# A change to a kernel

A Trainium2 kernel in raw Bass. Each change is traced through the code before it is run; then its result is given, and at the end why.

## The inputs

From the reference program:

~~~python
D_MODEL = 1024
BATCH = 1
SEQ = 256
DEPTH = 2
N_MIXERS = 2
MIX_WIDTH = 2 * D_MODEL
EPS = 1e-6
MEM_LEN = 256
MEM_HEADS = 4
MEM_WIDTH = MIX_WIDTH // 4
MEM_HEAD_DIM = MEM_WIDTH // MEM_HEADS
SSD_HEAD_DIM = 64
SSD_INNER = MIX_WIDTH - MEM_WIDTH
SSD_HEADS = SSD_INNER // SSD_HEAD_DIM
SSD_GROUPS = 4
SSD_HEADS_PER_GROUP = SSD_HEADS // SSD_GROUPS
SSD_STATE = 128
SSD_CONV = 4
SSD_CHUNK = 128
SSD_CONV_DIM = SSD_INNER + 2 * SSD_GROUPS * SSD_STATE
SSD_IN = SSD_INNER + SSD_CONV_DIM + SSD_HEADS + MEM_WIDTH
SB_HEAD_DIM = 128
SB_WIDTH = MIX_WIDTH - MEM_WIDTH
SB_HEADS = SB_WIDTH // SB_HEAD_DIM
SB_BLOCK = 128
SB_IN = 3 * SB_WIDTH + MEM_WIDTH
FFN_HIDDEN = ((-(-8 * D_MODEL // 3) + 255) // 256) * 256
N_SSD_LAYERS = (DEPTH + 1) // 2
N_SB_LAYERS = DEPTH // 2
kernel_name = "hybrid_ssd_stickbreak_memxattn_trunk"
~~~

The reference program's inputs, by name, type and shape:

~~~text
x: float32 [1, 256, 1024]
mem: float32 [1, 256, 1024]
mix_norm_g: float32 [2, 1024]
ffn_norm_g: float32 [2, 1024]
mem_norm_g: float32 [1024]
mem_w_kv: float32 [2, 1024, 1024]
mem_q_norm_g: float32 [2, 128]
mem_k_norm_g: float32 [2, 128]
ssd_w_in: float32 [1, 1024, 4632]
ssd_conv_w: float32 [1, 4, 2560]
ssd_conv_b: float32 [1, 2560]
ssd_dt_bias: float32 [1, 24]
ssd_a_log: float32 [1, 24]
ssd_d: float32 [1, 24]
ssd_norm_g: float32 [1, 1536]
ssd_w_out: float32 [1, 2048, 1024]
sb_w_in: float32 [1, 1024, 5120]
sb_q_norm_g: float32 [1, 128]
sb_k_norm_g: float32 [1, 128]
sb_w_out: float32 [1, 2048, 1024]
ffn_w_gate_up: float32 [2, 1024, 5632]
ffn_w_down: float32 [2, 2816, 1024]
~~~

## The kernel

This version passes the check below. Parts that the changes do not touch are left out, as marked.

~~~python
from contextlib import ExitStack
import concourse.bass as bass
from concourse import mybir
P = 128
SEQ, D, MEM = 256, 1024, 256
TOK = SEQ // P
KT = D // P
MIX = 2 * D
MEM_W = MIX // 4
MEM_HEADS = 4
INNER = MIX - MEM_W
GROUPS, STATE, HP = 4, 128, 64
HEADS = INNER // HP
HPG = HEADS // GROUPS
GW = INNER // GROUPS
CONV = 4
CONV_DIM = INNER + 2 * GROUPS * STATE
SB_HEADS = INNER // P
FFN = ((-(-8 * D // 3) + 255) // 256) * 256
EPS = 1e-6
FT = CONV_DIM // P
MT = MIX // P
HT = FFN // P
SCALE = float(P) ** -0.5
RING = 4
COLS = 512
UNIT_KT = 4
QM0 = INNER + CONV_DIM
DTQ = (HEADS + MEM_W) // 2
XB = INNER
IN0 = [("dtq0", QM0, DTQ), ("dtq1", QM0 + DTQ, DTQ),
       ("B", XB + INNER, COLS), ("C", XB + INNER + COLS, COLS),
       ("xs0", XB, COLS), ("xs1", XB + COLS, COLS), ("xs2", XB + 2 * COLS, COLS),
       ("km0", 0, COLS), ("vm0", MEM_W, COLS), ("km1", 0, COLS), ("vm1", MEM_W, COLS),
       ("z0", 0, COLS), ("z1", COLS, COLS), ("z2", 2 * COLS, COLS)]
IN1 = [("qm1", 3 * INNER, COLS)] + [(f"k{j}", INNER + j * COLS, COLS) for j in range(3)] + \
      [b for j in range(3) for b in ((f"q{j}", j * COLS, COLS), (f"v{j}", 2 * INNER + j * COLS, COLS))]
FFN_BLOCKS = FFN // 256
OUT0_ROWS = [12, 0, 14, 2, 4, 6, 8, 10]
OUT1_ROWS = [12, 14, 0, 2, 4, 6, 8, 10]
DOWN_ROWS = list(range(0, HT, 2))
# ... lines 42 to 49 left out
UNITS = U_DOWN1 + len(DOWN_ROWS)
U_SEG = 17
# ... lines 52 to 59 left out
GC = [(g, c) for g in range(GROUPS) for c in range(TOK)]
HEAD_NORMS = ["qm0", "km0", "km1", "qm1", "k0", "k1", "k2", "q0", "q1", "q2"]
PLAN = {u: [] for u in range(-1, UNITS)}
def _plan():
    def at(u, *steps):
        PLAN[u] += steps
    def block_end(name):
        names = [n for n, _, _ in IN0]
        if name in names:
            return U_IN0 + 2 * names.index(name) + 1
        return U_IN1 + 2 * [n for n, _, _ in IN1].index(name) + 1
    def input_transposes(u, p):
        at(u, *[("xT", p, t, h) for t in range(TOK) for h in range(2)])
    at(-1, ("par", 0))
    input_transposes(-1, 0)
    at(1, ("par", 1))
    at(2, ("dt",))
    at(5, ("cs",))
    at(6, ("memnorm",))
    at(8, ("csT",))
    at(5, ("hT", "qm0", 0), ("hT", "qm0", 1))
    for i, u in enumerate((6, 8, 10, 12, 14)):
        for h in range(2):
            at(u + h, ("xb", i, h))
            if i >= 3:
                continue
            at(u + h + 1, ("silu", i, h))
        if i == 0:
            at(7, ("memT", 0, 0), ("memT", 0, 1))
        elif i == 1:
# ... lines 90 to 108 left out
    def memory_attention(l, u_scores, u_p, u_o):
        for u, (hp, t) in zip(u_scores, [(0, 0), (0, 1), (1, 0), (1, 1)]):
            at(u, ("sc", l, hp, t))
            at(u + 1, ("pn", l, hp, t))
        for hp in range(2):
            at(u_p[2 * hp], ("pT", l, 2 * hp))
            at(u_p[2 * hp + 1], ("pT", l, 2 * hp + 1))
            at(u_o[hp], ("mo", l, hp))
        for steps in PLAN.values():
            if ("mo", l, 0) in steps and ("pT", l, 2) in steps:
                assert steps.index(("mo", l, 0)) < steps.index(("pT", l, 2))
# ... lines 120 to 148 left out
NO_BANK = ("gate", "silu", "seg", "segm", "pn", "dt", "memnorm", "sps", "zd", "hn")
EARLY, MIDDLE = ("seg", "pn", "zd", "sps", "hn"), ("segm",)
USES = {s: i for i, s in enumerate(s for u in sorted(PLAN) for s in PLAN[u] if s[0] not in NO_BANK)}
NAT = {"qm0": ("hT", "qm0", 1), "B": ("xb", 0, 1), "C": ("xb", 1, 1), "xs0": ("xb", 2, 1),
       "xs1": ("xb", 3, 1), "xs2": ("xb", 4, 1), "km0": ("hT", "km0", 1), "km1": ("hT", "km1", 1)}
NAT.update({n: ("hT", n, 1) for n in ("qm1", "k0", "k1", "k2", "q0", "q1", "q2")})
NAT_ORDER = list(NAT)
assert HEAD_NORMS == [n for n in NAT_ORDER if n[0] in "kq"]
CONV_TILES = [12, 16, 0, 4, 8]
def trunk(nc, x, mem, mix_norm_g, ffn_norm_g, mem_norm_g, mem_w_kv, mem_q_norm_g, mem_k_norm_g,
          ssd_w_in, ssd_conv_w, ssd_conv_b, ssd_dt_bias, ssd_a_log, ssd_d, ssd_norm_g, ssd_w_out,
          sb_w_in, sb_q_norm_g, sb_k_norm_g, sb_w_out, ffn_w_gate_up, ffn_w_down, out):
    F, R, I32 = mybir.dt.float32, mybir.dt.float32r, mybir.dt.int32
    ACT, ALU, AX = mybir.ActivationFunctionType, mybir.AluOpType, mybir.AxisListType
    ctx = ExitStack()
    with ctx:
        def sb(name, shape, dt=F):
            return ctx.enter_context(nc.sbuf_tensor(name, shape, dt))
        def under(specs):
            guards = [nc.sbuf_tensor(*s) for s in specs]
            made = [g.__enter__() for g in guards]
            for g in reversed(guards):
                g.__exit__(None, None, None)
            return made
        UW = UNIT_KT * COLS
        raw = under([(f"raw{i}", [P, UW], F) for i in range(RING)])
        lo = [sb(f"lo{i}", [P, UW], R) for i in range(RING)]
        hi = [sb(f"hi{i}", [P, UW], R) for i in range(RING)]
        aT_hi = sb("aT_hi", [P, KT, SEQ], R)
        aT_lo = sb("aT_lo", [P, KT, SEQ], R)
# ... lines 179 to 181 left out
        hg2 = sb("hg", [P, 2, 4, P])
        hg = [hg2[:, i] for i in range(2)]
# ... lines 184 to 187 left out
        ones = sb("ones", [P, P])
        tgt_r, ones_r = sb("tgt_r", [P, P], R), sb("ones_r", [P, P], R)
        ROWS_A, ROWS_B = 80 + 20 + 8, 16 + 12 + 6
        vrow = sb("vrow", [P, 3, P])
        vcol = sb("vcol", [P, ROWS_A + ROWS_B + 16])
# ... lines 193 to 196 left out
        def cols(n):
            taken[0] += n
            return small[:, taken[0] - n:taken[0]]
        bias_b, alog_b, d_b = cols(HEADS), cols(HEADS), cols(HEADS)
        dtv, dta, dt = cols(2 * HEADS), cols(2 * HEADS), cols(2 * HEADS)
        da, cs, ecs, dte = cols(2 * HEADS), cols(2 * HEADS), cols(HEADS), cols(HEADS)
# ... lines 203 to 225 left out
        mT_hi = sb("mT_hi", [P, KT, SEQ], R)
        mT_lo = sb("mT_lo", [P, KT, SEQ], R)
# ... lines 228 to 237 left out
        def qmT(l, h):
            return qmT0[:, h:h + 2, :] if l == 0 else hg[h // 2].rearrange("p (a b) t -> p a (b t)", a=2)
        acc = [[ctx.enter_context(nc.psum_tensor(f"acc{i}{j}", [P, COLS], F)) for j in range(2)]
               for i in range(2)]
        bank = [ctx.enter_context(nc.psum_tensor(f"bank{i}", [P, COLS], F)) for i in range(4)]
        cs_rows = nc.dram_tensor("cs_rows", (TOK * GROUPS, HPG * P), F, kind="Internal").ap()
        sems = {}
        def S(name):
            if name not in sems:
                sems[name] = ctx.enter_context(nc.semaphore(name))
            return sems[name]
        raw_landed = [S(f"raw_landed{i}") for i in range(RING)]
        hi_ready, lo_ready, unit_used = S("hi_ready"), S("lo_ready"), S("unit_used")
        acc_done = S("acc_done")
        acc_free = [S(f"acc_free{i}") for i in range(2)]
        bank_full = [S(f"bank_full{i}") for i in range(4)]
        bank_read = [S(f"bank_read{i}") for i in range(4)]
        def col_unit(w, c0, width, half):
            rows = w[half * UNIT_KT * P:(half + 1) * UNIT_KT * P, c0:c0 + width]
            return rows.rearrange("(t p) n -> p t n", p=P)
        def gate_up_unit(l, j, half):
            return [col_unit(ffn_w_gate_up[l], g * FFN + j * 256, 256, half) for g in range(2)]
        def row_unit(w, kt):
            return w[kt * P:(kt + 2) * P, :].rearrange("(t p) n -> p t n", p=P)
        SRC = []
        for name, c0, width in IN0:
# ... lines 264 to 272 left out
        LANDED = []
        for u, (src, _) in enumerate(SRC):
            LANDED.append((LANDED[u - RING] if u >= RING else 0) + 16 * (2 if isinstance(src, list) else 1))
        ENDS = {}
        for i, (name, _, width) in enumerate(IN0):
            ENDS[U_IN0 + 2 * i + 1] = ("block", A_IN0 + i, name, width)
        for i, (name, _, width) in enumerate(IN1):
# ... lines 280 to 286 left out
        for u in sorted(ENDS):
            kind, a = ENDS[u][:2]
            done_before[a] = total
            total += 3 if kind == "rows" else 1
        def wait_acc(eng, u, j, rows_j=None):
            kind, a = ENDS[u][:2]
            if j == (3 if kind == "rows" else 1):
                eng.wait_ge(unit_used, u + 1)
            else:
                eng.wait_ge(acc_done, done_before[a] + j + 1)
        ROWS_AT = [A_OUT0, A_DOWN0, A_OUT1, A_DOWN1]
        MODE = {}
# ... lines 299 to 307 left out
        def wait_acc_read(eng, a, j):
            eng.wait_ge(acc_free[a % 2], col_free[a] - TOK + j + 1)
        def T(step):
            return bank[USES[step] % 4]
        def wait_full(eng, step):
            eng.wait_ge(bank_full[USES[step] % 4], USES[step] // 4 + 1)
        def wait_read(eng, step):
            eng.wait_ge(bank_read[USES[step] % 4], USES[step] // 4 + 1)
        def filled(step, ins):
            ins.then_inc(bank_full[USES[step] % 4], 1)
        def read(step, ins):
            ins.then_inc(bank_read[USES[step] % 4], 1)
        BLOCK_ACC = {n: A_IN0 + i for i, (n, _, _) in enumerate(IN0)}
        BLOCK_ACC.update({n: A_IN1 + i for i, (n, _, _) in enumerate(IN1)})
        def natb(name):
            return nat[NAT_ORDER.index(name) % 2]
        def each(ap, n):
            return ap.unsqueeze(2).broadcast_to([P, ap.shape[1], n])
        def whole(ap, k):
            return ap.unsqueeze(1).broadcast_to([P, k, ap.shape[1]])
        def heads_of(c, g, n=HPG, first=0):
            at = c * HEADS + g * HPG + first
            return slice(at, at + n)
        def conv_w(j, ft):
            return vcol[:, j * FT + ft:j * FT + ft + 1]
        def conv_b(ft):
            return vcol[:, 80 + ft:81 + ft]
        MIX_G = ROWS_A + ROWS_B
        XT_GAIN = [MIX_G, ROWS_A, MIX_G + KT, ROWS_A + KT, 100]
        NORM_G = ROWS_A + 16
        MQ, MK, SQ_, SK_ = ROWS_A + 28, ROWS_A + 30, ROWS_A + 32, ROWS_A + 33
        def xt_index(step):
            if step[0] == "memT":
                return 4 + 2 * step[1] + step[2]
            _, p, t, h = step
            return (0 if p == 0 else 4 + 4 * p) + 2 * t + h
        def weights(h):
            c = slice(0, SEQ) if h % 2 == 0 else slice(SEQ, SEQ + P)
            return lsb[:, h // 2 % 2 * 2:h // 2 % 2 * 2 + 2, c]
        SC_ORDER = [(l, hp, t) for l in range(2) for hp in range(2) for t in range(TOK)]
        block = ctx.enter_context(nc.Block())
        @block.sync
        def _(sp):
            def x_in(t):
                for h in range(2):
                    c = slice(h * COLS, (h + 1) * COLS)
                    sp.dma_start(xr[:, t, c], x[0, t * P:(t + 1) * P, c]).then_inc(S(f"x_landed{t}{h}"), 16)
            def cs_out():
                wait_read(sp, ("csT",))
                sp.dma_start(cs_rows.rearrange("k (h t) -> (k h) t", h=HPG),
                             vrow[0:TOK * HEADS, 2, :]).then_inc(S("cs_rows_written"), 16)
            def decays_in(i):
                g, c = GC[i]
                sp.wait_ge(S("cs_rows_written"), 16)
                if i >= 3:
                    wait_full(sp, ("yd", *GC[i - 3]))
                k = c * GROUPS + g
                sp.dma_start(segs[i % 3].rearrange("p h t -> p (h t)"),
                             cs_rows[k:k + 1, :].broadcast_to([P, HPG * P])).then_inc(S(f"decays_landed{i % 3}"), 16)
            for u in range(UNITS):
                if u in (0, 2):
                    x_in(u // 2)
                if u == RING + 3:
                    for t in range(TOK):
                        sp.dma_start(memn[:, t, :], mem[0, t * P:(t + 1) * P, :]).then_inc(S("mem_landed"), 16)
                src, n = SRC[u]
                if u >= RING:
                    sp.wait_ge(unit_used, u - RING + 1)
                srcs = src if isinstance(src, list) else [src]
                dst = raw[u % RING][:, 0:n].rearrange("p (t g n) -> p t g n", t=srcs[0].shape[1], g=len(srcs))
                for g, part in enumerate(srcs):
                    sp.dma_start(dst[:, :, g, :], part).then_inc(raw_landed[u % RING], 16)
                if u == 8 + RING:
                    cs_out()
# ... lines 382 to 384 left out
        def _(pool):
            nc.gpsimd.memset(ones[:], 1.0).then_inc(S("ones_made"), 1)
            pool.wait_ge(S("ones_made"), 1)
            for m, op, cm, step in ((ident, ALU.is_equal, 1, -1), (tle, ALU.is_ge, -1, 1),
# ... lines 389 to 431 left out
            def diag_mask(v):
                return nc.gpsimd.tensor_tensor(v, v, whole(tlt[:], 2), ALU.mult)
# ... lines 434 to 452 left out
        def _(act):
            made = [0]
            def link(ins):
                made[0] += 1
                ins.then_inc(S("act_seq"), 1)
                act.wait_ge(S("act_seq"), made[0])
            def f(out_, in_, func=ACT.Copy, **k):
                return nc.scalar.activation(out_, in_, func, **k)
            act.dma_start(vrow[0:16, 2, :], mix_norm_g.rearrange("l (f p) -> (l f) p", p=P)).then_inc(S("gain_landed"), 16)
            act.preload_act_table_set("natural_log_exp_and_others")
            split_at = [0]
            def split_to(u):
                while split_at[0] < min(u, UNITS):
                    v = split_at[0]
                    n = SRC[v][1]
                    act.wait_ge(raw_landed[v % RING], LANDED[v])
                    f(hi[v % RING][:, 0:n], raw[v % RING][:, 0:n]).then_inc(hi_ready, 1)
                    split_at[0] += 1
            ssq_sums = [0]
            def sum_squares(p, src):
                i = ssq_sums[0]
                for t in range(TOK):
                    f(sq[:], src[:, t, :], ACT.Square, accum_out=ssq_x[:, t:t + 1]).then_inc(S("x_ssq"), 1)
                    act.wait_ge(S("x_ssq"), TOK * i + t + 1)
                ssq_sums[0] += 1
            def end_block(u, a, name, width):
                rs = rstd_x[4 if name[1:2] == "m" and name[0] in "kv" else (0 if u < U_OUT0 else 2)]
                if name == "dtq0":
                    act.wait_ge(S("rstd"), 1)
                if name == "km0":
                    act.wait_ge(S("rstd"), 2)
                if name == "qm1":
                    act.wait_ge(S("rstd"), 4)
                if name in NAT_ORDER and NAT_ORDER.index(name) >= 2:
                    wait_full(act, NAT[NAT_ORDER[NAT_ORDER.index(name) - 2]])
                for t in range(TOK):
                    wait_acc(act, u, t)
                    ps, r = acc[a % 2][t], rs[:, t:t + 1]
                    if name == "dtq0":
                        link(f(dtv[:, t * HEADS:(t + 1) * HEADS], ps[:, 0:HEADS], scale=r))
                        last = f(natb("qm0")[:, t, 0:width - HEADS], ps[:, HEADS:width], scale=r)
                    elif name == "dtq1":
                        last = f(natb("qm0")[:, t, DTQ - HEADS:MEM_W], ps[:, 0:width], scale=r)
                    elif name[0] == "z":
                        j = int(name[1])
                        last = f(zs[:, t, j * COLS:(j + 1) * COLS], ps[:], ACT.Silu if j else ACT.Copy, scale=r)
                    elif name[:2] == "vm":
                        last = f(vm[int(name[2])][:, t, :], ps[:], scale=r)
                    elif name[0] == "v":
                        j = int(name[1])
                        last = f(vn[:, t, j * COLS:(j + 1) * COLS], ps[:], scale=r)
                    else:
                        last = f(natb(name)[:, t, :], ps[:], scale=r)
                    last.then_inc(acc_free[a % 2], 1)
                name = "qm0" if name == "dtq1" else name
                if name in HEAD_NORMS:
                    i = HEAD_NORMS.index(name)
                    wait_acc_read(act, a, 1)
                    wait_acc_read(act, a - 1, 1)
                    if i:
                        act.wait_ge(S("nat_normed"), i)
                    f(sq[:], natb(name)[:].rearrange("p t n -> p (t n)"), ACT.Square).then_inc(S("squares"), 1)
            def dt_scan():
                act.wait_ge(S("dt_biased"), 1)
                link(f(dta, dtv, ACT.Abs))
                link(f(dta, dta, ACT.Exp, scale=-1.0))
                f(dta, dta, ACT.Ln, bias=1.0).then_inc(S("dt_log"), 1)
                act.wait_ge(S("head_vectors_landed"), 48)
                f(alog_b, alog_b, ACT.Exp).then_inc(S("dt_log"), 1)
            def step_xT(step):
                i = xt_index(step)
                mem_ = step[0] == "memT"
                t, h = step[-2:]
                dst = (mT_hi if mem_ else aT_hi)[:, 4 * h:4 * h + 4, t * P:(t + 1) * P]
                act.wait_ge(S("hg"), i + 1)
                f(dst, hg[i % 2]).then_inc(S("aT_hi"), 1)
            def conv_first(i, h):
                step, n = ("xb", i, h), 2 * i + h
                ft = CONV_TILES[i] + 2 * h
                wait_full(act, step)
                if n >= 2:
                    act.wait_ge(S("conv_silu"), n - 1)
                for q in range(2):
                    last = f(conv[n % 2][:, q, :], T(step)[:, q * SEQ:(q + 1) * SEQ], ACT.Identity,
                             scale=conv_w(3, ft + q), bias=conv_b(ft + q))
                last.then_inc(S("conv_first"), 1)
            def conv_silu(i, h):
                wait_read(act, ("xb", i, h))
                if i >= 3 and h == 0:
                    wait_full(act, ("xsn", i - 3, 1))
                dst = bcT[:, 4 * i + 2 * h:4 * i + 2 * h + 2, :] if i < 2 else xsT[:, 2 * h:2 * h + 2, :]
                f(dst, conv[h][:], ACT.Silu).then_inc(S("conv_silu"), 1)
            def steps(step):
                kind = step[0]
                if kind in ("xT", "memT"):
# ... lines 548 to 666 left out
                    wait_full(act, step)
                    f(oT_hi1[:, step[1], :], T(step)[:, 0:SEQ]).then_inc(S("O_hi"), 1)
            for u in range(-1, UNITS):
                if ("xT", 0, 0, 0) in PLAN[u] or u in ENDS and ENDS[u][0] == "rows":
                    if u == UNITS - 1:
                        break
                    for t in range(TOK):
                        if u >= 0:
                            split_to(u + 2 + t)
                        for step in PLAN[u]:
                            if step[0] == "xT" and step[2] == t:
                                steps(step)
                        if u < 0:
                            split_to(u + 3 + t)
                    split_to(u + 4)
                    if u == -1:
                        for t in range(TOK):
                            for h in range(2):
# ... lines 685 to 722 left out
        def _(dve):
            made = [0]
            def link(ins):
                made[0] += 1
                ins.then_inc(S("dve_seq"), 1)
                dve.wait_ge(S("dve_seq"), made[0])
            v = nc.vector
            split_at = [0]
            def split_to(u):
                while split_at[0] < min(u, UNITS):
                    w = split_at[0]
                    n = SRC[w][1]
                    dve.wait_ge(hi_ready, w + 1)
                    v.tensor_tensor(lo[w % RING][:, 0:n], raw[w % RING][:, 0:n],
                                    hi[w % RING][:, 0:n].bitcast(F), ALU.subtract).then_inc(lo_ready, 1)
                    split_at[0] += 1
            def rsqrt(dst, ssq, n, count, done, nth):
                a, h, t = v8[:, 0:n], h8[:, 0:n], t8[:, 0:n]
                link(v.tensor_scalar(a, ssq, 1.0 / count, EPS, ALU.mult, ALU.add))
                link(v.tensor_scalar(t.bitcast(I32), a.bitcast(I32), 1, None, ALU.logical_shift_right))
                link(v.tensor_scalar(h, a, -0.5, None, ALU.mult))
                link(v.tensor_scalar(dst.bitcast(I32), t.bitcast(I32), -1.0, float(0x5f3759df), ALU.mult, ALU.add))
                for i in range(3):
                    link(v.tensor_tensor(t, dst, dst, ALU.mult))
                    link(v.tensor_tensor(t, t, h, ALU.mult))
                    last = v.scalar_tensor_tensor(dst, t, 1.5, dst, ALU.add, ALU.mult)
                    if i < 2:
                        link(last)
                last.then_inc(done, 1)
                dve.wait_ge(done, nth)
            def row_norm(p, i):
                dve.wait_ge(S("x_ssq"), TOK * i)
                rsqrt(rstd_x[p], ssq_x, 2, D, S("rstd"), i)
            def input_tile(first):
                halves = [first[:-1] + (h,) for h in range(2)]
                mem_, t = first[0] == "memT", first[-2]
                for h, step in enumerate(halves):
                    g0 = XT_GAIN[4 if mem_ else step[1]] + 4 * h
                    wait_full(dve, step)
                    v.tensor_tensor(hg[h], T(step)[:].rearrange("p (k t) -> p k t", k=4),
                                    each(vcol[:, g0:g0 + 4], P), ALU.mult).then_inc(S("hg"), 1)
                for h, step in enumerate(halves):
                    sl = (slice(None), slice(4 * h, 4 * h + 4), slice(t * P, (t + 1) * P))
                    dve.wait_ge(S("aT_hi"), xt_index(step) + 1)
                    read(step, v.tensor_tensor((mT_lo if mem_ else aT_lo)[sl], hg[h],
                                               (mT_hi if mem_ else aT_hi)[sl].bitcast(F), ALU.subtract))
            def steps(step):
                kind = step[0]
                if kind == "par" and step[1] == 0:
# ... lines 772 to 784 left out
                elif kind == "dt":
                    dve.wait_ge(S("head_vectors_landed"), 48)
                    for t in range(TOK):
                        wait_acc_read(dve, BLOCK_ACC["dtq0"], t)
                    b2 = dtv.rearrange("p (t h) -> p t h", t=TOK)
                    v.tensor_tensor(b2, b2, whole(bias_b, TOK), ALU.add).then_inc(S("dt_biased"), 1)
# ... lines 791 to 930 left out
                elif kind == "sps":
                    dve.wait_ge(S("sp_hi"), step[1] // 2 + 1)
                    v.tensor_tensor(sp_parts[1][:], spb[:], sp_parts[0][:].bitcast(F),
                                    ALU.subtract).then_inc(S("sp_lo"), 1)
                elif kind == "O":
                    h = step[1]
# ... lines 937 to 939 left out
            def head_norm(name):
                i = HEAD_NORMS.index(name)
                dve.wait_ge(S("squares"), i + 1)
                link(v.reduce_sum(ssq8, sq[:].rearrange("p (h n) -> p h n", n=P), axis=AX.X))
                rsqrt(r8, ssq8, 8, P, S("head_rstd"), i + 1)
                b = natb(name)[:].rearrange("p t (h n) -> p (t h) n", n=P)
                v.tensor_tensor(b, b, each(r8, P), ALU.mult).then_inc(S("nat_normed"), 1)
            for u in range(-1, UNITS):
                rows = u in ENDS and ENDS[u][0] == "rows"
                if u == -1 or rows:
                    if u == -1:
                        steps(("par", 0))
                    i = ENDS[u][2] + 1 if rows else 0
                    if rows:
                        split_to(u + 2)
                    for t in range(TOK):
                        for h in range(2 if rows else 0):
                            wait_acc(dve, u, 2 * t + h)
                            xs_ = xr[:, t, h * COLS:(h + 1) * COLS]
                            v.tensor_tensor(xs_, acc[(ENDS[u][1] + t) % 2][h][:], xs_,
                                            ALU.add).then_inc(S("x_added"), 1)
                        if rows:
                            split_to(u + 2 + t)
                        if u < UNITS - 1:
                            input_tile(("xT", i, t, 0))
                        if not rows:
                            split_to(u + 3 + t)
                    if u < UNITS - 1:
                        split_to(u + 4)
                        row_norm(i, i + 2 if i else 1)
                    continue
                for step in PLAN[u]:
                    if step[0] in EARLY:
# ... lines 973 to 977 left out
                if u in ENDS:
                    kind, a = ENDS[u][:2]
                    name = ENDS[u][2]
                    if kind == "ffn":
# ... lines 982 to 985 left out
                        for t in range(TOK):
                            dve.wait_ge(S("gate_silu"), TOK * n + t + 1)
                            v.scalar_tensor_tensor(un[:, j % 2, t, :], acc[a % 2][t][:, 256:512],
                                                   rstd_x[2 * l + 1][:, t:t + 1], sg[:, j % 2, t, :],
                                                   ALU.mult, ALU.mult).then_inc(acc_free[a % 2], 1)
                for step in PLAN[u]:
                    if step[0] not in EARLY + MIDDLE:
                        steps(step)
        @block.tensor
        def _(pe):
            mm = nc.tensor.matmul
            def begin(step):
                i = USES[step]
                if i >= 4:
                    pe.wait_ge(bank_read[i % 4], i // 4)
                return bank[i % 4]
            def tr(dst, src):
                return nc.tensor.transpose(dst, src, ident[:])
            def products(ps, stat_hi, stat_lo, mov_hi, mov_lo, first, last):
                mm(ps, stat_hi, mov_lo, start=first, stop=False)
                mm(ps, stat_hi, mov_hi, start=False, stop=False)
                return mm(ps, stat_lo, mov_hi, start=False, stop=last)
            def wait_acc_free(a, j):
                b = a - 2
                if b < 0:
                    return
                if b in MODE:
                    _, i, t = MODE[b]
                    pe.wait_ge(S("x_added"), 4 * i + 2 * t + j + 1)
                else:
                    wait_acc_read(pe, b, j)
            def col_products(u, a, half, t, width, act_hi, act_lo):
                s = u % RING
                pe.wait_ge(lo_ready, u + 1)
                if half == 0:
                    wait_acc_free(a, t)
                for k in range(UNIT_KT):
                    kt = half * UNIT_KT + k
                    tt, w = slice(t * P, (t + 1) * P), slice(k * width, (k + 1) * width)
                    last = products(acc[a % 2][t][:, 0:width], act_hi[:, kt, tt], act_lo[:, kt, tt],
                                    hi[s][:, w], lo[s][:, w], kt == 0, kt == KT - 1)
                return last
            def row_products(u, a, kt0, t, first, final, act_hi, act_lo):
                s = u % RING
                pe.wait_ge(lo_ready, u + 1)
                for h in range(2):
                    if first:
                        wait_acc_free(a + t, h)
                    for k in range(2):
                        tt, w = slice(t * P, (t + 1) * P), slice(k * D + h * COLS, k * D + (h + 1) * COLS)
                        last = products(acc[(a + t) % 2][h][:], act_hi[:, kt0 + k, tt], act_lo[:, kt0 + k, tt],
                                        hi[s][:, w], lo[s][:, w], first and k == 0, final and k == 1)
                    if final and (t, h) != (1, 1):
                        last.then_inc(acc_done, 1)
                return last
            def steps(step):
                kind = step[0]
                if kind in NO_BANK:
# ... lines 1044 to 1191 left out
            def wait_acc_read_all(a):
                for t in range(TOK):
                    wait_acc_read(pe, a, t)
            def inputs_ready(p, t):
                for h in range(2):
                    wait_read(pe, ("memT", t, h) if p == 4 else ("xT", p, t, h))
            def column_phase(u0, a0, p, widths, memory=()):
                for i, width in enumerate(widths):
                    u, a = u0 + 2 * i, a0 + i
                    operand = (mT_hi, mT_lo) if i in memory else (aT_hi, aT_lo)
                    if i == 0:
                        inputs_ready(p, 0)
                        col_products(u, a, 0, 0, width, *operand)
                        for h in range(2):
                            steps(("xT", p, 1, h))
                        col_products(u + 1, a, 1, 0, width, *operand).then_inc(acc_done, 1)
                        inputs_ready(p, 1)
                        col_products(u, a, 0, 1, width, *operand).then_inc(unit_used, 1)
                        for step in PLAN[u]:
                            steps(step)
                        col_products(u + 1, a, 1, 1, width, *operand).then_inc(unit_used, 1)
                        for step in PLAN[u + 1]:
                            steps(step)
                        continue
                    if memory and i == min(memory):
                        for t in range(TOK):
                            inputs_ready(4, t)
                    for half in range(2):
                        last = col_products(u + half, a, half, 0, width, *operand)
                        if half == 1:
                            last.then_inc(acc_done, 1)
                        col_products(u + half, a, half, 1, width, *operand).then_inc(unit_used, 1)
                        for step in PLAN[u + half]:
                            steps(step)
            def row_phase(u0, a0, p, rows, needs, act_hi, act_lo):
                def part(i, t):
                    return row_products(u0 + i, a0, rows[i], t, i == 0, i == len(rows) - 1, act_hi, act_lo)
                n = len(rows)
                for i in range(n - 2):
                    for step in needs(rows[i]):
                        wait_read(pe, step)
                    part(i, 0)
                    part(i, 1).then_inc(unit_used, 1)
                    for step in PLAN[u0 + i]:
                        steps(step)
                for i in (n - 2, n - 1):
                    for step in needs(rows[i]):
                        wait_read(pe, step)
                    part(i, 0)
                part(n - 2, 1).then_inc(unit_used, 1)
                for h in range(2 if p else 0):
                    steps(("xT", p, 0, h))
                part(n - 1, 1).then_inc(unit_used, 1)
            def keep_warm(n):
                for _ in range(n):
                    mm(bank[3][:, 0:P], ones[:], ones[:], start=True, stop=True)
            pe.wait_ge(S("ones_made"), 1)
            keep_warm(7)
            for step in PLAN[-1]:
                if step[:1] + step[2:3] != ("xT", 1):
                    steps(step)
            keep_warm(10)
            column_phase(U_IN0, A_IN0, 0, [b[2] for b in IN0], [i for i, b in enumerate(IN0) if b[0][1:2] == "m"])
            row_phase(U_OUT0, A_OUT0, 1, OUT0_ROWS,
                      lambda kt: [("mo", 0, (kt - 12) // 2)] if kt >= 12 else [("yT", kt // 2)], oT_hi0, oT_lo0)
# ... lines 1257 to 1264 left out
_INS = ["x", "mem", "mix_norm_g", "ffn_norm_g", "mem_norm_g", "mem_w_kv", "mem_q_norm_g", "mem_k_norm_g",
        "ssd_w_in", "ssd_conv_w", "ssd_conv_b", "ssd_dt_bias", "ssd_a_log", "ssd_d", "ssd_norm_g", "ssd_w_out",
        "sb_w_in", "sb_q_norm_g", "sb_k_norm_g", "sb_w_out", "ffn_w_gate_up", "ffn_w_down"]
def kernel(**inputs):
# ... lines 1269 to 1273 left out
    for name in _INS:
        a = np.ascontiguousarray(inputs[name])
        arrays[f"in_{name}"] = a
        args.append(nc.dram_tensor(f"in_{name}", a.shape, mybir.dt.from_np(a.dtype), kind="ExternalInput").ap())
    out = nc.dram_tensor("out", (1, SEQ, D), mybir.dt.float32, kind="ExternalOutput").ap()
# ... lines 1279 to 1281 left out
~~~

## The check

Each version is built for the chip and then run in the instruction-level simulator with its race detector on. The run must end, and the outputs must be finite and agree with the reference within bounds. A version can fail by a data race, a semaphore race, a deadlock, NaN or inf, wrong values, a read of memory that it has not written, or a refusal by the build. The simulator fills memory that was never written with NaN and refuses most reads of bytes that still belong to an earlier tile.

## Change 1, to the kernel above

~~~diff
--- before.py
+++ after.py
@@ -28,8 +28,8 @@
 QM0 = INNER + CONV_DIM
 DTQ = (HEADS + MEM_W) // 2
 XB = INNER
-IN0 = [("dtq0", QM0, DTQ), ("dtq1", QM0 + DTQ, DTQ),
-       ("B", XB + INNER, COLS), ("C", XB + INNER + COLS, COLS),
+IN0 = [("B", XB + INNER, COLS), ("dtq0", QM0, DTQ), ("dtq1", QM0 + DTQ, DTQ),
+       ("C", XB + INNER + COLS, COLS),
        ("xs0", XB, COLS), ("xs1", XB + COLS, COLS), ("xs2", XB + 2 * COLS, COLS),
        ("km0", 0, COLS), ("vm0", MEM_W, COLS), ("km1", 0, COLS), ("vm1", MEM_W, COLS),
        ("z0", 0, COLS), ("z1", COLS, COLS), ("z2", 2 * COLS, COLS)]
@@ -73,17 +73,16 @@
     at(-1, ("par", 0))
     input_transposes(-1, 0)
     at(1, ("par", 1))
-    at(2, ("dt",))
-    at(5, ("cs",))
-    at(6, ("memnorm",))
+    at(4, ("dt",))
+    at(6, ("cs",))
+    at(7, ("hT", "qm0", 0), ("hT", "qm0", 1), ("memnorm",))
     at(8, ("csT",))
-    at(5, ("hT", "qm0", 0), ("hT", "qm0", 1))
-    for i, u in enumerate((6, 8, 10, 12, 14)):
+    for i, u in enumerate((2, 8, 10, 12, 14)):
         for h in range(2):
             at(u + h, ("xb", i, h))
             if i >= 3:
                 continue
-            at(u + h + 1, ("silu", i, h))
+            at((u if i else 6) + h + 1, ("silu", i, h))
         if i == 0:
             at(7, ("memT", 0, 0), ("memT", 0, 1))
         elif i == 1:
@@ -149,7 +148,7 @@
 NO_BANK = ("gate", "silu", "seg", "segm", "pn", "dt", "memnorm", "sps", "zd", "hn")
 EARLY, MIDDLE = ("seg", "pn", "zd", "sps", "hn"), ("segm",)
 USES = {s: i for i, s in enumerate(s for u in sorted(PLAN) for s in PLAN[u] if s[0] not in NO_BANK)}
-NAT = {"qm0": ("hT", "qm0", 1), "B": ("xb", 0, 1), "C": ("xb", 1, 1), "xs0": ("xb", 2, 1),
+NAT = {"B": ("xb", 0, 1), "qm0": ("hT", "qm0", 1), "C": ("xb", 1, 1), "xs0": ("xb", 2, 1),
        "xs1": ("xb", 3, 1), "xs2": ("xb", 4, 1), "km0": ("hT", "km0", 1), "km1": ("hT", "km1", 1)}
 NAT.update({n: ("hT", n, 1) for n in ("qm1", "k0", "k1", "k2", "q0", "q1", "q2")})
 NAT_ORDER = list(NAT)
@@ -273,6 +272,17 @@
         LANDED = []
         for u, (src, _) in enumerate(SRC):
             LANDED.append((LANDED[u - RING] if u >= RING else 0) + 16 * (2 if isinstance(src, list) else 1))
+        PIECES = [2 if u < 2 else 1 for u in range(UNITS)]
+        def split_count(u, piece):
+            return sum(PIECES[:u]) + piece + 1
+        def piece_cols(u, piece):
+            n = SRC[u][1] // PIECES[u]
+            return slice(piece * n, (piece + 1) * n)
+        def wait_landed(eng, u, piece):
+            if piece == 0:
+                eng.wait_ge(raw_landed[u % RING], LANDED[u])
+            else:
+                eng.wait_ge(S(f"raw_rest{u}"), 16)
         ENDS = {}
         for i, (name, _, width) in enumerate(IN0):
             ENDS[U_IN0 + 2 * i + 1] = ("block", A_IN0 + i, name, width)
@@ -364,9 +374,19 @@
                 k = c * GROUPS + g
                 sp.dma_start(segs[i % 3].rearrange("p h t -> p (h t)"),
                              cs_rows[k:k + 1, :].broadcast_to([P, HPG * P])).then_inc(S(f"decays_landed{i % 3}"), 16)
-            for u in range(UNITS):
-                if u in (0, 2):
-                    x_in(u // 2)
+            def piece_in(u, piece):
+                src, n = SRC[u]
+                dst = raw[u][:, 0:n].rearrange("p (t n) -> p t n", t=UNIT_KT)
+                kk = slice(piece * 2, piece * 2 + 2)
+                sem = S(f"raw_rest{u}") if piece else raw_landed[u]
+                sp.dma_start(dst[:, kk, :], src[:, kk, :]).then_inc(sem, 16)
+            x_in(0)
+            piece_in(0, 0)
+            x_in(1)
+            piece_in(0, 1)
+            piece_in(1, 0)
+            piece_in(1, 1)
+            for u in range(2, UNITS):
                 if u == RING + 3:
                     for t in range(TOK):
                         sp.dma_start(memn[:, t, :], mem[0, t * P:(t + 1) * P, :]).then_inc(S("mem_landed"), 16)
@@ -461,13 +481,24 @@
             act.dma_start(vrow[0:16, 2, :], mix_norm_g.rearrange("l (f p) -> (l f) p", p=P)).then_inc(S("gain_landed"), 16)
             act.preload_act_table_set("natural_log_exp_and_others")
             split_at = [0]
+            def split_piece(v, piece):
+                c = piece_cols(v, piece)
+                wait_landed(act, v, piece)
+                f(hi[v % RING][:, c], raw[v % RING][:, c]).then_inc(hi_ready, 1)
             def split_to(u):
                 while split_at[0] < min(u, UNITS):
-                    v = split_at[0]
-                    n = SRC[v][1]
-                    act.wait_ge(raw_landed[v % RING], LANDED[v])
-                    f(hi[v % RING][:, 0:n], raw[v % RING][:, 0:n]).then_inc(hi_ready, 1)
+                    for piece in range(PIECES[split_at[0]]):
+                        split_piece(split_at[0], piece)
                     split_at[0] += 1
+            def first_inputs():
+                split_piece(0, 0)
+                for h in range(2):
+                    step_xT(("xT", 0, 0, h))
+                split_piece(0, 1)
+                for h in range(2):
+                    step_xT(("xT", 0, 1, h))
+                split_at[0] = 1
+                split_to(3)
             ssq_sums = [0]
             def sum_squares(p, src):
                 i = ssq_sums[0]
@@ -477,7 +508,7 @@
                 ssq_sums[0] += 1
             def end_block(u, a, name, width):
                 rs = rstd_x[4 if name[1:2] == "m" and name[0] in "kv" else (0 if u < U_OUT0 else 2)]
-                if name == "dtq0":
+                if name == "B":
                     act.wait_ge(S("rstd"), 1)
                 if name == "km0":
                     act.wait_ge(S("rstd"), 2)
@@ -667,18 +698,18 @@
                     wait_full(act, step)
                     f(oT_hi1[:, step[1], :], T(step)[:, 0:SEQ]).then_inc(S("O_hi"), 1)
             for u in range(-1, UNITS):
-                if ("xT", 0, 0, 0) in PLAN[u] or u in ENDS and ENDS[u][0] == "rows":
+                if u == -1 or u in ENDS and ENDS[u][0] == "rows":
                     if u == UNITS - 1:
                         break
-                    for t in range(TOK):
-                        if u >= 0:
+                    if u == -1:
+                        first_inputs()
+                    else:
+                        for t in range(TOK):
                             split_to(u + 2 + t)
-                        for step in PLAN[u]:
-                            if step[0] == "xT" and step[2] == t:
-                                steps(step)
-                        if u < 0:
-                            split_to(u + 3 + t)
-                    split_to(u + 4)
+                            for step in PLAN[u]:
+                                if step[0] == "xT" and step[2] == t:
+                                    steps(step)
+                        split_to(u + 4)
                     if u == -1:
                         for t in range(TOK):
                             for h in range(2):
@@ -728,13 +759,15 @@
                 dve.wait_ge(S("dve_seq"), made[0])
             v = nc.vector
             split_at = [0]
+            def split_piece(w, piece):
+                c = piece_cols(w, piece)
+                dve.wait_ge(hi_ready, split_count(w, piece))
+                v.tensor_tensor(lo[w % RING][:, c], raw[w % RING][:, c],
+                                hi[w % RING][:, c].bitcast(F), ALU.subtract).then_inc(lo_ready, 1)
             def split_to(u):
                 while split_at[0] < min(u, UNITS):
-                    w = split_at[0]
-                    n = SRC[w][1]
-                    dve.wait_ge(hi_ready, w + 1)
-                    v.tensor_tensor(lo[w % RING][:, 0:n], raw[w % RING][:, 0:n],
-                                    hi[w % RING][:, 0:n].bitcast(F), ALU.subtract).then_inc(lo_ready, 1)
+                    for piece in range(PIECES[split_at[0]]):
+                        split_piece(split_at[0], piece)
                     split_at[0] += 1
             def rsqrt(dst, ssq, n, count, done, nth):
                 a, h, t = v8[:, 0:n], h8[:, 0:n], t8[:, 0:n]
@@ -753,19 +786,39 @@
             def row_norm(p, i):
                 dve.wait_ge(S("x_ssq"), TOK * i)
                 rsqrt(rstd_x[p], ssq_x, 2, D, S("rstd"), i)
+            def input_gain(step):
+                h = step[-1]
+                g0 = XT_GAIN[4 if step[0] == "memT" else step[1]] + 4 * h
+                wait_full(dve, step)
+                v.tensor_tensor(hg[h], T(step)[:].rearrange("p (k t) -> p k t", k=4),
+                                each(vcol[:, g0:g0 + 4], P), ALU.mult).then_inc(S("hg"), 1)
+            def input_lo(step):
+                mem_, (t, h) = step[0] == "memT", step[-2:]
+                sl = (slice(None), slice(4 * h, 4 * h + 4), slice(t * P, (t + 1) * P))
+                dve.wait_ge(S("aT_hi"), xt_index(step) + 1)
+                read(step, v.tensor_tensor((mT_lo if mem_ else aT_lo)[sl], hg[h],
+                                           (mT_hi if mem_ else aT_hi)[sl].bitcast(F), ALU.subtract))
             def input_tile(first):
                 halves = [first[:-1] + (h,) for h in range(2)]
-                mem_, t = first[0] == "memT", first[-2]
-                for h, step in enumerate(halves):
-                    g0 = XT_GAIN[4 if mem_ else step[1]] + 4 * h
-                    wait_full(dve, step)
-                    v.tensor_tensor(hg[h], T(step)[:].rearrange("p (k t) -> p k t", k=4),
-                                    each(vcol[:, g0:g0 + 4], P), ALU.mult).then_inc(S("hg"), 1)
-                for h, step in enumerate(halves):
-                    sl = (slice(None), slice(4 * h, 4 * h + 4), slice(t * P, (t + 1) * P))
-                    dve.wait_ge(S("aT_hi"), xt_index(step) + 1)
-                    read(step, v.tensor_tensor((mT_lo if mem_ else aT_lo)[sl], hg[h],
-                                               (mT_hi if mem_ else aT_hi)[sl].bitcast(F), ALU.subtract))
+                for step in halves:
+                    input_gain(step)
+                for step in halves:
+                    input_lo(step)
+            def first_inputs():
+                input_gain(("xT", 0, 0, 0))
+                input_gain(("xT", 0, 0, 1))
+                split_piece(0, 0)
+                input_lo(("xT", 0, 0, 0))
+                wait_read(dve, ("xT", 0, 0, 0))
+                input_gain(("xT", 0, 1, 0))
+                split_piece(0, 1)
+                input_lo(("xT", 0, 1, 0))
+                input_lo(("xT", 0, 0, 1))
+                wait_read(dve, ("xT", 0, 0, 1))
+                input_gain(("xT", 0, 1, 1))
+                input_lo(("xT", 0, 1, 1))
+                split_at[0] = 1
+                split_to(3)
             def steps(step):
                 kind = step[0]
                 if kind == "par" and step[1] == 0:
@@ -945,28 +998,26 @@
                 b = natb(name)[:].rearrange("p t (h n) -> p (t h) n", n=P)
                 v.tensor_tensor(b, b, each(r8, P), ALU.mult).then_inc(S("nat_normed"), 1)
             for u in range(-1, UNITS):
-                rows = u in ENDS and ENDS[u][0] == "rows"
-                if u == -1 or rows:
-                    if u == -1:
-                        steps(("par", 0))
-                    i = ENDS[u][2] + 1 if rows else 0
-                    if rows:
-                        split_to(u + 2)
+                if u == -1:
+                    steps(("par", 0))
+                    first_inputs()
+                    row_norm(0, 1)
+                    continue
+                if u in ENDS and ENDS[u][0] == "rows":
+                    i = ENDS[u][2] + 1
+                    split_to(u + 2)
                     for t in range(TOK):
-                        for h in range(2 if rows else 0):
+                        for h in range(2):
                             wait_acc(dve, u, 2 * t + h)
                             xs_ = xr[:, t, h * COLS:(h + 1) * COLS]
                             v.tensor_tensor(xs_, acc[(ENDS[u][1] + t) % 2][h][:], xs_,
                                             ALU.add).then_inc(S("x_added"), 1)
-                        if rows:
-                            split_to(u + 2 + t)
+                        split_to(u + 2 + t)
                         if u < UNITS - 1:
                             input_tile(("xT", i, t, 0))
-                        if not rows:
-                            split_to(u + 3 + t)
                     if u < UNITS - 1:
                         split_to(u + 4)
-                        row_norm(i, i + 2 if i else 1)
+                        row_norm(i, i + 2)
                     continue
                 for step in PLAN[u]:
                     if step[0] in EARLY:
@@ -1016,10 +1067,12 @@
                     wait_acc_read(pe, b, j)
             def col_products(u, a, half, t, width, act_hi, act_lo):
                 s = u % RING
-                pe.wait_ge(lo_ready, u + 1)
                 if half == 0:
                     wait_acc_free(a, t)
+                per = UNIT_KT // PIECES[u]
                 for k in range(UNIT_KT):
+                    if k % per == 0:
+                        pe.wait_ge(lo_ready, split_count(u, k // per))
                     kt = half * UNIT_KT + k
                     tt, w = slice(t * P, (t + 1) * P), slice(k * width, (k + 1) * width)
                     last = products(acc[a % 2][t][:, 0:width], act_hi[:, kt, tt], act_lo[:, kt, tt],
@@ -1027,7 +1080,7 @@
                 return last
             def row_products(u, a, kt0, t, first, final, act_hi, act_lo):
                 s = u % RING
-                pe.wait_ge(lo_ready, u + 1)
+                pe.wait_ge(lo_ready, split_count(u, 0))
                 for h in range(2):
                     if first:
                         wait_acc_free(a + t, h)
@@ -1199,6 +1252,17 @@
                 for i, width in enumerate(widths):
                     u, a = u0 + 2 * i, a0 + i
                     operand = (mT_hi, mT_lo) if i in memory else (aT_hi, aT_lo)
+                    if p == i == 0:
+                        for half in range(2):
+                            for t in range(TOK):
+                                wait_read(pe, ("xT", 0, t, half))
+                                last = col_products(u + half, a, half, t, width, *operand)
+                                if half == 1 and t == 0:
+                                    last.then_inc(acc_done, 1)
+                            last.then_inc(unit_used, 1)
+                            for step in PLAN[u + half]:
+                                steps(step)
+                        continue
                     if i == 0:
                         inputs_ready(p, 0)
                         col_products(u, a, 0, 0, width, *operand)
@@ -1244,13 +1308,14 @@
                 part(n - 1, 1).then_inc(unit_used, 1)
             def keep_warm(n):
                 for _ in range(n):
-                    mm(bank[3][:, 0:P], ones[:], ones[:], start=True, stop=True)
+                    mm(acc[1][0][:, 0:P], ones[:], ones[:], start=True, stop=True)
             pe.wait_ge(S("ones_made"), 1)
             keep_warm(7)
             for step in PLAN[-1]:
-                if step[:1] + step[2:3] != ("xT", 1):
-                    steps(step)
-            keep_warm(10)
+                steps(step)
+                if step == ("xT", 0, 0, 1):
+                    keep_warm(4)
+            keep_warm(2)
             column_phase(U_IN0, A_IN0, 0, [b[2] for b in IN0], [i for i, b in enumerate(IN0) if b[0][1:2] == "m"])
             row_phase(U_OUT0, A_OUT0, 1, OUT0_ROWS,
                       lambda kt: [("mo", 0, (kt - 12) // 2)] if kt >= 12 else [("yT", kt // 2)], oT_hi0, oT_lo0)
~~~

### Trace

1. Hunks in order.
   - `IN0`: B moves to units 0-1, dtq0 to 2-3, dtq1 to 4-5.
   - `_plan`: dt goes 2→4, cs 5→6, hT qm0 5→7, memnorm 6→7, and `("xb", 0, h)` 6+h→2+h. Its silu stays at 7 and 8.
   - `NAT`: B takes nat[0], qm0 nat[1].
   - `PIECES`: units 0 and 1 are split in two, with new semaphores raw_rest0 and raw_rest1.
   - SP: x and weight pieces interleave.
   - ACT and DVE: `first_inputs`, `split_piece`; the wait on rstd moves to B.
   - PE: lo_ready waits per piece, a new first block, and keep_warm into acc[1][0].

2. Do the piece counts agree? `split_count` gives 1, 2 for unit 0; 3, 4 for unit 1; 5 for unit 2; u+3 afterwards. ACT increments hi_ready and DVE increments lo_ready once per piece, in that order. raw_landed[0] gets 16 from piece 0 of unit 0, and unit 4 raises it to LANDED[4] = 32. raw_rest0 has one DMA and a wait for 16. Each piece has its own semaphore, so the Trainium skill's warning about two DMAs sharing one does not bite. Columns 0:1024 and 1024:2048 match k 0-1 and k 2-3 at width 512. The counts close.

3. Can the pieces clash in memory? `under` releases raw before lo is made, so lo may lie over raw. The subtract reads and writes the same columns of a piece. Piece 1's DMA writes the other half, so an early lo of piece 0 does not touch it.

4. Do ACT and DVE block each other in `first_inputs`?
   - DVE makes hg 1 and 2, then waits for hi_ready 1, which ACT made first.
   - `input_lo(0,0,0)` needs aT_hi 1, which needs hg 1.
   - `wait_read` follows, then gain (0,1,0) rewrites hg[0]: ACT's read is covered by aT_hi 1, DVE's own by that wait.
   - hi_ready 2 comes from ACT after aT_hi 2. `input_lo(0,1,0)` waits for aT_hi 3, made after hg 3.
   - Gain (0,1,1) rewrites hg[1] after `wait_read(0,0,1)`; aT_hi 4 follows hg 4.

   There is no cycle.

5. Which banks do the first steps take? `("par", 0)` is not in `NO_BANK`, so it is use 0; the four xT are uses 1 to 4, on banks 1, 2, 3, 0. PE now issues all of `PLAN[-1]` in list order. Use 4 waits for bank_read[0] ≥ 1, the read of par 0, which DVE does first. keep_warm no longer touches bank 3; acc[1][0] is first used by a=1 on the same PE with start set, where matmuls complete in program order.

6. Is the new first block fed? Half 0 reads kt 0-3, written by xT h=0; half 1 reads kt 4-7, from h=1. `wait_read(pe, ("xT", 0, t, half))` covers aT_lo, and DVE made that only after aT_hi. acc[0][0] and acc[0][1] are separate banks, so the two open groups do not clear each other's bits. One acc_done after half 1 t 0 and unit_used 1 and 2 are what `wait_acc` expects for the block.

7. nat reuse: C has index 2 and waits for xb (0,1); xs0 has index 3 and waits for hT qm0 1. dtq0 and dtq1 write nat[1], and C comes later into nat[0]. The rstd wait is now on B, the first block. These close.

8. sq reuse: memnorm and head squares share sq if memnorm calls `sum_squares`. In the `PLAN[7]` list hT qm0 still stands before memnorm, so that order is kept. conv_first (1,0) at u=8 needs conv_silu ≥ 1, from silu (0,0) at u=7; (1,1) at u=9 needs 2, from u=8. No cycle here.

9. What does the early xb step read? `conv_first` on ACT uses `scale=conv_w(3, ft + q), bias=conv_b(ft + q)`, columns of vcol in 0..99. `XT_GAIN` and `ROWS_A` place these outside the 16 gain columns at `MIX_G`, which par 0 makes. They therefore belong to `("par", 1)`, planned at u=1. Its vcol writer is in the left-out lines; the DVE branch `if kind == "par" and step[1] == 0` suggests DVE also handles part 1.

10. What ordered that before? At u=2 came dt: DVE ran `v.tensor_tensor(b2, ...).then_inc(S("dt_biased"), 1)` after par 1, and ACT's `dt_scan` waited on dt_biased before any xb at u=6. This gave ACT an edge from beyond DVE's par 1. Now dt is at u=4, behind xb (0,0) at 2 and xb (0,1) at 3.

11. Does another wait replace it? Uses: par 1 is 5 (bank 1), xb (0,0) is 6 (bank 2), xb (0,1) is 7 (bank 3), provided the left-out plan lines add nothing at units 0-2.
    - `wait_full(act, ("xb", 0, 0))` rests on PE, whose begin waits for bank_read[2] ≥ 1, the read of xT (0,0,1). Only use 9 would wait for par 1's bank.
    - PE's unit 2 needs lo_ready 5, which DVE gave in `split_to(3)` before u=0.
    - `end_block` for B waits for rstd 1, made at u=-1, before par 1.
    - `if n >= 2` skips the conv_silu wait for n=0 and 1.
    - ACT's split waits concern DMAs, from unit 4 on released by unit_used, which rests on lo pieces; those for units up to 4 need nothing from par 1.

    So no printed line orders vcol's write before ACT's read. PE's queue order says only that par 1's transposes preceded xb's, not that their copy to vcol finished.

12. Could it be only timing? DVE usually reaches par 1 well before PE ends unit 2, so values would probably be right. If DVE were late, columns would be unwritten and NaN. A race detector needs the missing edge, not the bad timing. A wait inside ACT's left-out xb branch, or in PE's, could still close it.

13. Weighing: pieces, banks and the first-tile handshake hold. The exposed access is ACT's read of the convolution weights in vcol at u=2, whose old edge through dt_biased moved to u=4. The forecast is a data race on vcol, less certain because the par and xb branches are partly left out.

Verdict before the run: it fails with a data race (chance of passing: 34 in 100).

### Result

The version failed with a data race.

~~~text
RaceCondition: Single-core race (core 0)
READ(vcol) without proper synchronization with prior op WRITE(vcol) which is DVE instruction #30, but this READ is only synchronized with DVE instructions through #27.
Prior Instruction I-1616 : DVE TensorCopy wait:S[bank_full1]>=2 out=[dt.float32@vcol_set:[[158, 128], [1, 108]]] in=[dt.float32@bank1_set:[[512, 128], [1, 108]]]  update:S[dve_seq]++1
Current Instruction I-569 : ACT Activation wait:S[bank_full2]>=2 out=[dt.float32@zs_set+1024:[[3072, 128], [1, 256]]] in=[dt.float32@bank2_set:[[512, 128], [1, 256]], dt.float32@vcol_set+92:[[158, 128], [1, 1]], dt.float32@vcol_set+72:[[158, 128], [1, 1]], 0] func=ActivationFunctionType.Identity 
~~~

## Trying a fix

Step 11 found it: ACT I-569 is `conv_first(0, 0)`, reading vcol columns 92 and 72 after only `bank_full2` ≥ 2; DVE I-1616, #30, is par 1's copy. ACT must await that step's `bank_read`, likely incremented after the copy; returning dt would undo the reordering.

~~~diff
--- before.py
+++ after.py
@@ -560,4 +560,6 @@
             def conv_first(i, h):
                 step, n = ("xb", i, h), 2 * i + h
+                if n == 0:
+                    wait_read(act, ("par", 1))
                 ft = CONV_TILES[i] + 2 * h
                 wait_full(act, step)
~~~

Par 1 is use 5, so ACT waits for `bank_read[1]` ≥ 2 before its first convolution read; later calls follow in ACT's order. Copy I-1616 carries the wait on `bank_full1`, which suggests the read signal comes after it. DVE reaches par 1 at u=1, so ACT's wait at u=2 should close no cycle. The left-out par branch and a second fault behind the moved norm steps are the remaining risks. Chance of passing: 77 in 100.

The patched version passed the check.

The pass confirms that waiting for par 1's read orders its copy before the first convolution read; the patched version was not run on a chip. It cures the fault and keeps the whole change, giving up ACT's freedom to pass par 1. PE could hold that wait before its xb step instead. The signal's place rested on left-out lines, as said. "after only `bank_full2` ≥ 2": ACT had also waited for `rstd`.

## Why change 1 failed

The deciding rule is the Trainium skill's architecture page: engines run in parallel and order only through semaphores. Before the change, the printed plan put `cs` and two `hT` on uses 6 to 8, so xb (0,0) was use 9 (if left-out plan lines add none) and `begin` waited for par 1's read, besides the dt chain. The change put xb (0,0) on use 6, in bank 2, and `dt` behind it at u=4, so both orders were lost. A chip could then read the `vcol` columns before they are written, if DVE were late; this was not run on a chip.

The trace in hindsight. The forecast was right. Steps 9 to 11 decided it: vcol as the buffer, par 1 as use 5, the step as use 6, and no wait between them; the message bears them out.

Step 10 is incomplete. It names only the `dt_biased` edge, while the printed plan also had the step on use 9, bank 1, whose `begin` waits for par 1's read.

Steps 9, 11 and 12 rested on left-out lines for par 1's writer, for extra bank uses, and for a possible hidden wait. The result settles these: DVE writes it, the bank counts stand, and no wait ordered the pair. Step 8's sharing of sq stays conditional, but the patched version passed, so the check found no second fault behind the first.

To carry over. When a plan step is moved earlier, look again at every wait that stood before its reads: those that its own engine passed in earlier steps, those that the engine feeding it passed in earlier steps, and the one of its bank slot in the ring. Any of these may also have ordered a constant that another engine writes and the step reads.
